# A change to a kernel

A Trainium2 kernel in raw Bass. Each change is traced through the code before it is run; then its result is given, and at the end why.

## The inputs

From the reference program:

~~~python
D_MODEL = 1024
BATCH = 1
SEQ = 256
DEPTH = 2
N_MIXERS = 2
N_RET = (DEPTH + 1) // 2
N_LRU = DEPTH // 2
RET_HEADS = D_MODEL // 256
RET_DK = 256
RET_DV = 2 * RET_DK
RET_QK_W = RET_HEADS * RET_DK
RET_V_W = RET_HEADS * RET_DV
RET_CHUNK = 128
ROPE_BASE = 10000.0
LRU_WIDTH = 1536
LRU_BLOCK = 256
LRU_BLOCKS = LRU_WIDTH // LRU_BLOCK
LRU_CONV = 4
LRU_C = 8.0
D_FF = ((8 * D_MODEL // 3 + 255) // 256) * 256
NORM_EPS = 1e-6
DEPTH_2 = 1
GRID_W = 64
CTX_LEN = 256
D_SSD = D_MODEL
SSD_HEADDIM = 64
SSD_HEADS = D_SSD // SSD_HEADDIM
SSD_GROUPS = 4
SSD_HEADS_PER_GROUP = SSD_HEADS // SSD_GROUPS
SSD_STATE = 128
CONV_W = 5
CHUNK = 128
CONV_DIM = D_SSD + 2 * SSD_GROUPS * SSD_STATE
D_FOURIER = D_MODEL // 2
FOURIER_GROUPS = 4
FOURIER_CH = D_FOURIER // FOURIER_GROUPS
D_MIX = D_SSD + D_FOURIER
D_PROJ = D_SSD + CONV_DIM + 2 * SSD_HEADS + D_FOURIER
N_EXPERT_GROUPS = 4
EXPERTS_PER_GROUP = 8
N_EXPERTS = N_EXPERT_GROUPS * EXPERTS_PER_GROUP
TOP_K_INNER = 2
def setup_inputs(seed=0):
    out = dict(first_inputs(seed))
    for name, value in second_inputs(seed + 1).items():
        if name != "x":
            out[name + "_2"] = value
    return out
def setup_inputs(seed=0):
    import zlib
    import numpy as np
    out = dict(_drawn_inputs(seed))
    spreads = {}
    factors = {'lru_gate_b': 14.461,
     'ctx_2': 4.232,
     'norm1_2': 2.885,
     'conv_b_2': 8.0,
     'd_skip_2': 200.0,
     'ssd_norm_2': 3.546,
     'b_rg_2': 21.957,
     'b_re_2': 18.345,
     'norm2_2': 3.251}
    for name, (base, spread) in spreads.items():
        noise = np.random.default_rng([zlib.crc32(name.encode()), seed]).standard_normal(out[name].shape)
        drawn = base * np.exp(spread * noise) if base else spread * noise
        out[name] = jnp.asarray(drawn.astype(out[name].dtype))
    for name, factor in factors.items():
        out[name] = (out[name] * factor).astype(out[name].dtype)
    return out
~~~

## The kernel

This version passes the check below. Parts that the changes do not touch are left out, as marked.

~~~python
from contextlib import ExitStack
import numpy as np
import concourse.bass as bass
from concourse import mybir
F32 = mybir.dt.float32
I32 = mybir.dt.int32
ALU = mybir.AluOpType
ACT = mybir.ActivationFunctionType
AX_X = mybir.AxisListType.X
P = 128
T = 256
D = 1024
KD = D // P
EPS = 1e-6
HEADS, DK, DV = 4, 256, 512
KV = HEADS * DV // P
LW = 1536
KL = LW // P
LCONV = 4
LPAD = LCONV - 1
FF = 2816
KF = FF // P
SH, SP_, SG_, SN = 16, 64, 4, 128
KX, KB = D // P, SG_ * SN // P
CONV = 5
CPAD = CONV // 2
ND = 2 * SH
FG = 4
NG, NJ, FE = 4, 8, 512
NE = NG * NJ
KE = FE // P
CAP = 64
UNIT = 4096
BPU = UNIT // P
RING = 6
ROT = 6
STAT, MODB = 6, 7
_VEC = [("norm_g", 8 * KD), ("lconv_w", LCONV * KL), ("lconv_b", KL), ("lgate_b", 2 * KL), ("a_param", KL),
# ... lines 39 to 45 left out
NVEC = _n
STREAM = [("mod", 0, 2), ("ret_q", 0, 2), ("ret_k", 0, 2), ("ret_g", 0, 4), ("ret_v", 0, 4), ("ret_out", 0, 4),
# ... lines 48 to 56 left out
DENSE = _n
EXPERT_UNITS = 3 * NE
BODY = 12
TILE, _seq = {}, []
def _tiles(name, n):
    _seq.extend((name, i) for i in range(n))
# ... lines 63 to 78 left out
TURN_LAG = 3
# ... lines 80 to 92 left out
def head_order():
    yield "cb", 0
    yield "row", 0
    yield "row", 1
    for h in range(SH):
        if h + 2 < SH:
            if (h + 2) % 4 == 0:
                yield "cb", (h + 2) // 4
            yield "row", h + 2
        yield "y", h
# ... lines 103 to 113 left out
def two_blocks(nc, a, out):
    ctx = ExitStack()
    with ctx:
        def sb(name, shape, dt=F32):
            return ctx.enter_context(nc.sbuf_tensor(name, shape, dt))
        def sem(name):
            return ctx.enter_context(nc.semaphore(name))
        ps = ctx.enter_context(nc.psum_tensor("ps", [P, 8, 512], F32))
        ring = [sb(f"ring{s}", [P, UNIT]) for s in range(RING)]
        X = sb("X", [P, KD, T])
# ... lines 124 to 139 left out
        HM = sb("HM", [P, 2 * KD, T])
        SQ = sb("SQ", [P, KD, T])
        work = sb("work", [P, 13888])
        H, M = HM[:, 0:KD, :], HM[:, KD:2 * KD, :]
# ... lines 144 to 146 left out
        def cut(v, *dims):
            if len(dims) == 1:
                return v
            if len(dims) == 2:
                return v.rearrange("p (a b) -> p a b", b=dims[1])
            return v.rearrange("p (a b c) -> p a b c", b=dims[1], c=dims[2])
        def at(off, *dims, of=None):
            return cut((work if of is None else of)[:, off:off + int(np.prod(dims))], *dims)
        def col(name, i=0, n=1, rows=P):
            return vec[0:rows, VOFF[name][0] + i:VOFF[name][0] + i + n]
# ... lines 157 to 171 left out
        def r_tiles(i, n=1):
            return M[:, i:i + n, :] if i < KD else lr_tail[:, i - KD:i - KD + n, :]
# ... lines 174 to 202 left out
        rt = at(704, 24, 64)
        S2, SGb, SGt = at(2240, 2, T), at(2752, 2, T), at(3264, 2, T)
        xg = at(3776, KD, P)
        gs, hs, hT = at(4800, FE), at(5312, FE), at(6848, KE, P)
# ... lines 207 to 211 left out
        s = {n: sem(n) for n in (
# ... lines 213 to 217 left out
            "m_ready", "even_head", "y_ready", "exp_arg", "exp_ready", "msk_ready", "route_ready", "moe_init",
            "eq_ready", "sel_ready", "gath_full", "xg_ready", "sc_full", "sc_free", "gu_full", "gs_ready",
            "hs_ready", "ht_full", "ht_ready", "y_full", "yp_ready", "out_done", "dve_step", "act_step")}
        def bank(t):
            return ps[:, t % ROT, :]
        def await_room(pe, t):
            if t >= ROT:
                pe.wait_ge(bank_read[t % ROT], t // ROT)
        def await_full(eng, t):
            eng.wait_ge(bank_full[t % ROT], t // ROT + 1)
        def await_read(eng, t):
            eng.wait_ge(bank_read[t % ROT], t // ROT + 1)
        NORMS = [("h", 0), ("x", 0), ("h", 1), ("x", 1), ("h", 2), ("x", 2), ("h", 3), ("x", 3), ("h", 4), ("h", 5),
                 ("h", 6), ("h", 7), ("h", 8)]
        def await_norm(eng, n):
            kind, i = NORMS[n]
            eng.wait_ge(s["h_ready"] if kind == "h" else s["x_ready"], (KD if kind == "h" else 4) * (i + 1))
# ... lines 235 to 243 left out
            def expert_round(r):
                with sp.Fori(0, EXPERT_UNITS // BODY) as b:
                    for j in range(BODY):
                        u = DENSE + j
                        sp.wait_ge(slot_used[u % RING], b * (BODY // RING) + r * (EXPERT_UNITS // RING) + u // RING)
                        sp.dma_start(ring[u % RING][:, :], a["experts"][bass.ds(b * BODY + j, 1)]
                                     .rearrange("u p n -> (u p) n")).then_inc(slot_full[u % RING], 16)
# ... lines 251 to 275 left out
        def _(pe):
            left = []
            def weights(name, i):
                u = UNIT_AT[name, i]
                pe.wait_ge(slot_full[u % RING], 16 * (u // RING + 1))
                if 0 < u < DENSE - 1:
                    left.append(slot_used[(u - 1) % RING])
                return ring[u % RING]
            def mm(o, l, r, start, stop, inc=None):
                i = pe.matmul(o, l, r, start=start, stop=stop)
                if left:
                    assert inc is None
                    i.then_inc(left.pop(), 1)
                elif inc is not None:
                    i.then_inc(inc, 1)
# ... lines 291 to 304 left out
            def modulation(i):
                w = weights("mod", i)
                if i == 0:
                    pe.wait_ge(s["csil_ready"], 1)
                for m in range(4):
                    for c in range(KD):
                        b = m * KD + c
                        mm(ps[:, MODB, (4 * i + m) * 2:(4 * i + m) * 2 + 2], w[:, b * P:(b + 1) * P], csil[:, c, :],
                           c == 0, c == KD - 1, s["mod_full"] if m == 3 and c == KD - 1 else None)
            def norm_sums(squares):
                for j in range(4):
                    squares(j)
                    for c in (2 * j, 2 * j + 1):
                        mm(ps[:, STAT, 0:T], ones[:, :], SQ[:, c, :], c == 0, c == KD - 1,
                           s["stats_full"] if c == KD - 1 else None)
            def squares_of_input(i):
                return lambda j: pe.wait_ge(s["sq_ready"], 4 * i + j + 1)
            def squares_of_tiles(name):
                return lambda j: await_read(pe, TILE[name, j])
            def h_tiles(i):
                return lambda c: pe.wait_ge(s["h_ready"], KD * i + c + 1)
            def turned(t, srcs, last=True):
                for n, src in enumerate(srcs):
                    i = pe.transpose(bank(t)[:, n * P:(n + 1) * P], src, ident[:, :])
                i.then_inc(bank_full[t % ROT], 1)
# ... lines 330 to 344 left out
            def scores(h):
                t = TILE[f"s{h}", 0]
                await_room(pe, t)
                pe.wait_ge(s["rope_done"], 4 + h + 1)
                for c in range(2):
                    mm(bank(t)[:, 0:T], k[:, 2 * h + c, 0:P], q[:, 2 * h + c, :], c == 0, c == 1)
                for c in range(2):
                    mm(bank(t)[:, T:T + P], k[:, 2 * h + c, P:T], q[:, 2 * h + c, P:T], c == 0, c == 1,
                       bank_full[t % ROT] if c == 1 else None)
            def values(h):
                await_read(pe, TILE[f"s{h}", 0])
                await_read(pe, TILE["v", 2 * h + 1])
                t0, t1 = TILE[f"o{h}", 0], TILE[f"o{h}", 1]
                await_room(pe, t0)
                mm(bank(t0), sT[:, h % 2, 0:P], v[:, 0, h * DV:(h + 1) * DV], True, True, bank_full[t0 % ROT])
                await_room(pe, t1)
                mm(bank(t1), sT[:, h % 2, P:T], v[:, 0, h * DV:(h + 1) * DV], True, False)
                mm(bank(t1), sT[:, h % 2, T:T + P], v[:, 1, h * DV:(h + 1) * DV], False, True, bank_full[t1 % ROT])
            def turn_head(h):
                for tau in range(2):
                    t = TILE[f"t{h}", tau]
                    await_room(pe, t)
                    await_read(pe, TILE[f"o{h}", tau])
                    turned(t, [on[:, (2 * h + tau) % 4, c * P:(c + 1) * P] for c in range(4)])
# ... lines 369 to 380 left out
            def ffn(layer, i):
                gemm(f"ffn_in{layer}", f"ffn_in{layer}", 2 * KF, KD, lambda c: H[:, c, :], h_tiles(i))
                gemm(f"ffn_out{layer}", f"ffn_out{layer}", KD, KF, lambda c: hidden[:, c, :],
                     lambda c: await_read(pe, TILE[f"ffn_in{layer}", c // 2 * 2 + 1]))
# ... lines 385 to 416 left out
            def turn(m):
                pe.wait_ge(s["wt_ready"], m + 1)
                t = TILE["turn", m]
                await_room(pe, t)
                blocks = [wctx[:, m % 2, 0:P], wctx[:, m % 2, P:T]]
                if m < KX:
                    blocks += [xs_lat[:, m, 0:P], xs_lat[:, m, P:T]]
                turned(t, blocks)
# ... lines 425 to 435 left out
                mm(bank(t)[0:ND, :], wdt[:, c, :], hcat[:, c, :], c == 0, c == KD - 1,
                   bank_full[t % ROT] if c == KD - 1 else None)
            for m in range(KB):
                gemm("ssd_c", "ssd_in", 1, KD, lambda c: hcat[:, c, T:2 * T], per=1, first_block=m * KD,
                     first_tile=KX + KB + m)
                if m < TURN_LAG:
                    turn(KX + KB - TURN_LAG + m)
            gemm("ssd_z", "ssd_z", KX, KD, lambda c: hcat[:, c, T:2 * T])
            gemm("ssd_f", "ssd_f", FG, KD, lambda c: hcat[:, c, T:2 * T])
            t = TILE["dt_tok", 0]
            await_room(pe, t)
            pe.wait_ge(s["dt_ready"], 1)
            for n, src in enumerate((a_lat[:, 0:P], a_lat[:, P:T], dtx[:, T:T + P], dtx[:, T + P:2 * T],
                                     dtx[:, 0:P], dtx[:, P:T])):
                i = pe.transpose(bank(t)[:, n * ND:(n + 1) * ND], src, ident[0:ND, 0:ND])
            i.then_inc(bank_full[t % ROT], 1)
            pe.wait_ge(s["xw_ready"], 4)
            await_read(pe, TILE["turn", KX + KB - 1])
            await_read(pe, TILE["turn", KX + KB - 2])
            for g in range(SG_):
                t = TILE["state", g]
                await_room(pe, t)
                for d in range(2):
                    for tau in range(2):
                        mm(bank(t)[:, d * 256:(d + 1) * 256], b_tok[:, tau, g * P:(g + 1) * P],
                           xw[:, 2 * d + tau, g * 256:(g + 1) * 256], tau == 0, tau == 1,
                           bank_full[t % ROT] if d == 1 and tau == 1 else None)
            pe.wait_ge(s["wt_ready"], KX + 2 * KB)
            for kind, i in head_order():
                if kind == "cb":
                    t = TILE["cb", i]
                    await_room(pe, t)
                    for j in range(2):
                        mm(bank(t)[:, j * T:(j + 1) * T], b_lat[:, i, j * P:(j + 1) * P], c_lat[:, i, :], True, True,
                           bank_full[t % ROT] if j == 1 else None)
                elif kind == "row":
                    t = TILE["row", i]
                    await_room(pe, t)
                    for d in range(2):
                        n = d * SH + i
                        mm(bank(t)[:, d * T:(d + 1) * T], ident[0:ND, n:n + 1].to_broadcast([ND, P]), a_lat[:, :], True,
                           True, bank_full[t % ROT] if d == 1 else None)
                else:
                    t = TILE["y", i // 2]
                    if i % 2 == 0:
                        await_room(pe, t)
                    if i == 0:
                        await_read(pe, TILE["state", 2])
                        await_read(pe, TILE["state", 3])
                    pe.wait_ge(s["m_ready"], i + 1)
                    rows = slice((i % 2) * SP_, (i % 2 + 1) * SP_)
                    xh = [xs_tok[:, 2 + j, i * SP_:(i + 1) * SP_] for j in range(2)]
                    dm, par = decm[:, i % 2], i % 2
                    state_of = h0[:, i // 4, :]
                    lo = (i % 4) * SP_
                    mm(bank(t)[rows, 0:T], xh[0], dm[:, 0, 0:T], True, False)
                    mm(bank(t)[rows, 0:P], xh[0], dm[:, 0, T:T + P], False, False)
                    mm(bank(t)[rows, P:T], xh[1], dm[:, 1, 0:P], False, False)
                    mm(bank(t)[rows, 0:T], xh[1], dm[:, 1, P:P + T], False, False)
                    mm(bank(t)[rows, 0:T], state_of[:, lo:lo + SP_], ce[:, par, 0:T], False, False)
                    mm(bank(t)[rows, 0:T], state_of[:, 256 + lo:256 + lo + SP_], ce[:, par, T:2 * T], False, True,
                       bank_full[t % ROT] if i % 2 == 1 else s["even_head"])
            def fourier(g):
                t = TILE["dft", 3 * g]
                await_room(pe, t)
                if g == 0:
                    await_read(pe, TILE["ssd_f", 1])
                    pe.wait_ge(s["ld_wfour"], 16)
                for tau in range(2):
                    mm(bank(t)[:, tau * 256:(tau + 1) * 256], mix[:, KX + g, tau * P:(tau + 1) * P], ccs, True, True,
                       bank_full[t % ROT] if tau == 1 else None)
                await_room(pe, t + 1)
                await_read(pe, t)
                for n, (tau, part, tab) in enumerate(((0, 0, clx), (1, 0, clx), (0, 1, slx), (1, 1, slx))):
                    lo = tau * 256 + part * P
                    mm(bank(t + 1)[:, 0:T], zz[:, g % 2, lo:lo + P], tab[:, tau, :], n == 0, n == 3,
                       bank_full[(t + 1) % ROT] if n == 3 else None)
                await_room(pe, t + 2)
                await_read(pe, t + 1)
                mm(bank(t + 2)[:, 0:T], wfour[:, g, :], spec[:, g % 2, :], True, True, bank_full[(t + 2) % ROT])
            fourier(0)
            norm_sums(squares_of_input(6))
            for g in range(1, FG):
                fourier(g)
            gemm("mix_out", "mix_out", KD, KX + FG, lambda c: mix[:, c, :],
                 lambda c: pe.wait_ge(s["h_ready"], KD * 6 + c + 1) if c < KX else await_read(pe, TILE["dft", 3 * (c - KX) + 2]))
            norm_sums(squares_of_input(7))
            pe.wait_ge(s["ld_route"], 16)
            pe.wait_ge(s["h_ready"], KD * 8)
            t = TILE["route", 0]
            for tau in range(2):
                for half in range(2):
                    tt = TILE["t_tok", 2 * tau + half]
                    await_room(pe, tt)
                    turned(tt, [H[:, 4 * half + c, tau * P:(tau + 1) * P] for c in range(4)])
            await_room(pe, t)
            for tau in range(2):
                for c in range(KD):
                    mm(bank(t)[:, tau * 64:tau * 64 + NG + NE], H[:, c, tau * P:(tau + 1) * P], wroute[:, c, :],
                       c == 0, c == KD - 1, bank_full[t % ROT] if tau == 1 and c == KD - 1 else None)
            t = TILE["route", 1]
            await_room(pe, t)
            pe.wait_ge(s["msk_ready"], 1)
            mm(bank(t)[:, 0:NE], upper[:, :], msk[:, 0, :], True, True)
            mm(bank(t)[:, NE:2 * NE], ones[:, :], msk[:, 0, :], True, False)
            mm(bank(t)[:, NE:2 * NE], upper[:, :], msk[:, 1, :], False, True)
            mm(bank(t)[:, 2 * NE:3 * NE], ones[:, :], msk[:, 0, :], True, False)
            mm(bank(t)[:, 2 * NE:3 * NE], ones[:, :], msk[:, 1, :], False, True, bank_full[t % ROT])
            for j in range(4):
                await_read(pe, TILE["t_tok", j])
            pe.wait_ge(s["route_ready"], 1)
            pe.wait_ge(s["moe_init"], 1)
            n_rounds = pe.value_load(rounds[0:1, 0:1], min_val=1, max_val=T // CAP)
            def scatter(use0, n0, par):
                for part in range(4):
                    pe.wait_ge(s["sc_free"], use0 + (n0 + part + 1))
                    for m in range(2):
                        c = 2 * part + m
                        i = pe.matmul(ps[:, 6 + (n0 + part) % 2, m * T:(m + 1) * T], yp[:, c * P:(c + 1) * P],
                                      SGt[:, par, :], start=True, stop=True)
                    i.then_inc(s["sc_full"], 1)
            def gather(par, count):
                pe.wait_ge(s["sel_ready"], count)
                for c in range(KD):
                    for tau in range(2):
                        i = pe.matmul(ps[:, 2 + c // 4, (c % 4) * P:(c % 4 + 1) * P],
                                      t_tok[:, tau, c * P:(c + 1) * P], S2[:, par, tau * P:(tau + 1) * P],
                                      start=tau == 0, stop=tau == 1)
                i.then_inc(s["gath_full"], 1)
            gather(0, 1)
            with pe.Fori(0, n_rounds) as r:
                with pe.Fori(0, EXPERT_UNITS // BODY) as b:
                    turns = r * (EXPERT_UNITS // BODY) + b
                    for par in range(2):
                        pair = turns * 2 + par
                        def expert_weights(j):
                            u = DENSE + 6 * par + j
                            pe.wait_ge(slot_full[u % RING], turns * (16 * BODY // RING) + 16 * (u // RING + 1))
                            left.append(slot_used[(u - 2) % RING])
                            return ring[u % RING]
                        pe.wait_ge(s["xg_ready"], pair * 2 + 2)
                        for up in range(2):
                            w = expert_weights(2 * up), expert_weights(2 * up + 1)
                            for c in range(KD):
                                for e in range(2):
                                    mm(ps[e * CAP:(e + 1) * CAP, up, :], xg[:, c, e * CAP:(e + 1) * CAP],
                                       w[e][:, c * FE:(c + 1) * FE], c == 0, c == KD - 1,
                                       s["gu_full"] if e == 1 and c == KD - 1 else None)
                        pe.wait_ge(s["sc_free"], turns * 10 + (5 * par + 1))
                        for tau in range(2):
                            i = pe.transpose(ps[:, 6 + 5 * par % 2, tau * P:(tau + 1) * P],
                                             SGb[:, par, tau * P:(tau + 1) * P], ident[:, :])
                        i.then_inc(s["sc_full"], 1)
                        gather(1 - par, pair + 2)
                        pe.wait_ge(s["hs_ready"], pair + 1)
                        for c in range(KE):
                            i = pe.transpose(ps[:, 0, c * P:(c + 1) * P], hs[:, c * P:(c + 1) * P], ident[:, :])
                        i.then_inc(s["ht_full"], 1)
                        pe.wait_ge(s["yp_ready"], pair + 1)
                        scatter(turns * 10, 5 * par + 1, 1 - par)
                        pe.wait_ge(s["ht_ready"], pair + 1)
                        w = expert_weights(4), expert_weights(5)
                        for c in range(KE):
                            for half in range(2):
                                for e in range(2):
                                    lo = c * D + half * 512
                                    mm(ps[e * CAP:(e + 1) * CAP, 4 + half, :], hT[:, c, e * CAP:(e + 1) * CAP],
                                       w[e][:, lo:lo + 512], c == 0, c == KE - 1,
                                       s["y_full"] if e == 1 and c == KE - 1 and half == 1 else None)
            pe.wait_ge(s["yp_ready"], n_rounds * (NE // 2) + 1)
            scatter(n_rounds * (5 * NE // 2), 0, 1)
            norm_sums(squares_of_input(8))
        @block.scalar
        def _(act):
            steps = [0]
            def fn(o, i, f, inc=None, **kw):
                x = act.activation(o, i, f, **kw)
                if inc is not None:
                    x.then_inc(inc, 1)
                return x
            def settle(x):
                x.then_inc(s["act_step"], 1)
                steps[0] += 1
                act.wait_ge(s["act_step"], steps[0])
            def read(t, o, f=ACT.Copy, cols=512, **kw):
                await_full(act, t)
                fn(o, bank(t)[:, 0:cols], f, bank_read[t % ROT], **kw)
            def pairs(v, j):
                return v[:, 2 * j:2 * j + 2, :].rearrange("p a b -> p (a b)")
            def squares(src, ready):
                for j in range(4):
                    ready(j)
                    fn(pairs(SQ, j), pairs(src, j), ACT.Square, s["sq_ready"])
            def inv_rms(n):
                act.wait_ge(s["stats_full"], n + 1)
                if n:
                    await_norm(act, n - 1)
                settle(fn(lnb[:, :], ps[:, STAT, 0:T], ACT.Ln, scale=1.0 / D, bias=col("eps")))
                fn(rstd[:, :], lnb[:, :], ACT.Exp, s["rstd_ready"], scale=-0.5)
            def mixer_out(name):
                for j in range(4):
                    t = TILE[name, j]
                    await_full(act, t)
                    fn(pairs(M, j), bank(t), ACT.Copy)
                    fn(pairs(SQ, j), bank(t), ACT.Square, bank_read[t % ROT])
            def x_after(i):
                return lambda j: act.wait_ge(s["x_ready"], 4 * i + j + 1)
            act.wait_ge(s["ld_vec"], 16)
            fn(csil[:, :, :].rearrange("p a b -> p (a b)"), col("c", 0, 2 * KD), ACT.Silu, s["csil_ready"])
            act.wait_ge(s["ld_x"], 16)
            squares(X, lambda j: None)
            inv_rms(0)
            act.wait_ge(s["lsp_dve"], 1)
            fn(lsp[:, 0, :], lsp[:, 0, :], ACT.Exp, s["lsp_act"], scale=-1.0)
            act.wait_ge(s["lsp_dve"], 2)
            fn(lsp[:, 2, :], lsp[:, 1, :], ACT.Ln, s["lsp_act"])
            for j in range(8):
                read(TILE["g", j], pairs(sg, j), ACT.Silu)
            for j in range(8):
                h, tau = divmod(j, 2)
                read(TILE["v", j], v[:, tau, h * DV:(h + 1) * DV])
            for j in range(2 * HEADS):
                act.wait_ge(s["omv_ready"], j + 1)
                settle(fn(oln[:, j:j + 1], omv[:, j, 1:2], ACT.Ln, bias=col("eps")))
                fn(ors[:, j:j + 1], oln[:, j:j + 1], ACT.Exp, s["ors_ready"], scale=-0.5)
            mixer_out("ret_out")
            inv_rms(1)
            squares(X, x_after(0))
            inv_rms(2)
            def ffn(layer):
                for j in range(KF // 2):
                    tg, tu = TILE[f"ffn_in{layer}", 2 * j], TILE[f"ffn_in{layer}", 2 * j + 1]
                    if j >= 2:
                        await_read(act, tu - 4)
                    read(tg, act2[:, j % 2, :], ACT.Silu)
                mixer_out(f"ffn_out{layer}")
            ffn(0)
            inv_rms(3)
            squares(X, x_after(1))
            inv_rms(4)
            act.wait_ge(s["pads_zero"], 1)
            for j in range(KL // 2):
                t = TILE["lru_u", j]
                await_full(act, t)
                fn(upad[:, 2 * j:2 * j + 2, LPAD:], cut(bank(t), 2, T), ACT.Copy, bank_read[t % ROT])
            for j in range(KL // 2):
                read(TILE["lru_y", j], pairs(gy, j), ACT.Gelu_apprx_tanh)
            for n in range(KL // 2):
                for gate in range(2):
                    t = TILE["lru_gate", 2 * n + gate]
                    await_full(act, t)
                    for m in range(2):
                        i = 2 * n + m
                        o = (r_tiles(i) if gate == 0 else li[:, i:i + 1, :]).rearrange("p a b -> p (a b)")
                        fn(o, bank(t)[:, m * T:(m + 1) * T], ACT.Sigmoid, bank_read[t % ROT] if m == 1 else None,
                           bias=col("lgate_b", gate * KL + i))
            act.wait_ge(s["lsp_dve"], 3)
            for n in range(3):
                for i in range(4 * n, 4 * n + 4):
                    if i == 0:
                        await_read(act, TILE["lru_gate", KL - 1])
                        await_read(act, TILE["lru_gate", KL - 2])
                    fn(la[:, i, :], r_tiles(i)[:, 0, :], ACT.Exp, s["a_ready"] if i % 4 == 3 else None,
                       scale=nsp8[:, i:i + 1])
            for n in range(3):
                act.wait_ge(s["a_ready"], n + 1)
                for i in range(4 * n, 4 * n + 4):
                    fn(r_tiles(i)[:, 0, :], r_tiles(i)[:, 0, :], ACT.Tanh, s["th_ready"] if i % 4 == 3 else None,
                       scale=sp8[:, i:i + 1])
            for n in range(3):
                act.wait_ge(s["lsq_arg"], n + 1)
                u4 = uc[:, 4 * n:4 * n + 4, :].rearrange("p a b -> p (a b)")
                fn(u4, u4, ACT.Sqrt, s["lsq_ready"])
            mixer_out("lru_out")
            inv_rms(5)
# ... lines 711 to 720 left out
            def padded(m):
                t = TILE["ssd_in", m]
                await_full(act, t)
                if m >= 3:
                    act.wait_ge(s["conv_ready"], m - 2)
                if m < KX + KB:
                    fn(pad3[:, m % 3, :, CPAD:CPAD + T], cut(bank(t), 2, T), ACT.Copy, bank_read[t % ROT])
                else:
                    fn(pad3[:, m % 3, 1, CPAD:CPAD + T], bank(t)[:, 0:T], ACT.Copy, bank_read[t % ROT])
            def silu_tile(m):
                act.wait_ge(s["conv_ready"], m + 1)
                o = xs_lat[:, m, :] if m < KX else b_lat[:, m - KX, :] if m < KX + KB else c_lat[:, m - KX - KB, :]
                if m < KX + KB:
                    fn(wctx[:, m % 2, :], conv2[:, m % 2, 0, :], ACT.Silu)
                fn(o, conv2[:, m % 2, 1, :], ACT.Silu, s["wt_ready"])
            def turned_tile(m):
                t = TILE["turn", m]
                await_full(act, t)
                if m < KX:
                    fn(xs_tok[:, :, m * P:(m + 1) * P], cut(bank(t), 4, P), ACT.Copy, bank_read[t % ROT])
                else:
                    g = m - KX
                    fn(b_tok[:, :, g * P:(g + 1) * P], cut(bank(t)[:, 0:T], 2, P), ACT.Copy, bank_read[t % ROT])
# ... lines 744 to 788 left out
            def fourier(g):
                t = TILE["dft", 3 * g]
                read(t, zz[:, g % 2, :])
                read(t + 1, spec[:, g % 2, :], cols=T)
                read(t + 2, mix[:, KX + g, :], cols=T)
# ... lines 794 to 808 left out
            def gathered(count):
                act.wait_ge(s["gath_full"], count)
                for half in range(2):
                    fn(xg[:, 4 * half:4 * half + 4, :].rearrange("p a b -> p (a b)"), ps[:, 2 + half, :], ACT.Copy,
                       s["xg_ready"])
            gathered(1)
            with act.Fori(0, n_rounds) as r:
                with act.Fori(0, EXPERT_UNITS // BODY) as b:
                    for par in range(2):
                        pair = r * (NE // 2) + b * 2 + par
                        act.wait_ge(s["gu_full"], pair * 2 + 1)
                        fn(gs, ps[:, 0, :], ACT.Silu, s["gs_ready"])
                        act.wait_ge(s["ht_full"], pair + 1)
                        fn(hT[:, :, :].rearrange("p a b -> p (a b)"), ps[:, 0, :], ACT.Copy, s["ht_ready"])
                        gathered(pair + 2)
                        act.wait_ge(s["y_full"], pair + 1)
                        fn(yp, ps[:, 4:6, :].rearrange("p a b -> p (a b)"), ACT.Copy, s["yp_ready"])
            squares(X, x_after(4))
            inv_rms(12)
        @block.vector
        def _(dve):
            steps = [0]
            def settle(x):
                x.then_inc(s["dve_step"], 1)
                steps[0] += 1
                dve.wait_ge(s["dve_step"], steps[0])
            def tt(o, x, y, op, inc=None):
                i = dve.tensor_tensor(out=o, in0=x, in1=y, op=op)
                if inc is not None:
                    i.then_inc(inc, 1)
                return i
            def ts(o, x, s1, op0, s2=None, op1=None, inc=None):
                i = dve.tensor_scalar(o, x, s1, s2, op0, op1) if op1 is not None else dve.tensor_scalar(o, x, s1, None, op0)
                if inc is not None:
                    i.then_inc(inc, 1)
                return i
            def stt(o, x, sc, y, op0, op1, inc=None):
                i = dve.scalar_tensor_tensor(out=o, in0=x, scalar=sc, in1=y, op0=op0, op1=op1)
                if inc is not None:
                    i.then_inc(inc, 1)
                return i
            MUL, ADD, SUB, MAX, EQ = ALU.mult, ALU.add, ALU.subtract, ALU.max, ALU.is_equal
            def log1p_end(e, w, l, x, o):
                settle(ts(w, w, 1.0, SUB))
                settle(stt(o, w, 0.0, w, EQ, ADD))
                settle(dve.reciprocal(o, o))
                settle(tt(o, o, e, MUL))
                settle(tt(o, o, l, MUL))
                settle(stt(w, w, 0.0, e, EQ, MUL))
                settle(tt(o, o, w, ADD))
                settle(stt(o, x, 0.0, o, MAX, ADD))
            def normed(n, src, dst, gain, shift=None):
                dve.wait_ge(s["rstd_ready"], n + 1)
                for c in range(KD):
                    if shift is None:
                        stt(dst(c), src(c), gain(c), rstd[:, :], MUL, MUL, s["h_ready"])
                    else:
                        settle(stt(dst(c), src(c), gain(c), rstd[:, :], MUL, MUL))
                        ts(dst(c), dst(c), shift(c), ADD, inc=s["h_ready"])
            def add_normed(n, gain):
                dve.wait_ge(s["rstd_ready"], n + 1)
                for j in range(4):
                    for c in (2 * j, 2 * j + 1):
                        i = stt(M[:, c, :], M[:, c, :], gain(c), rstd[:, :], MUL, MUL)
                    settle(i)
                    x2 = X[:, 2 * j:2 * j + 2, :]
                    tt(x2, x2, M[:, 2 * j:2 * j + 2, :], ADD, s["x_ready"])
            def gain_of(i):
                return lambda c: col("norm_g", i * KD + c)
# ... lines 878 to 902 left out
            def decayed(h):
                t = TILE[f"s{h}", 0]
                await_full(dve, t)
                tt(sT[:, h % 2, :], bank(t)[:, 0:384], decay[:, h, :], MUL, bank_read[t % ROT])
# ... lines 907 to 916 left out
            def gated(h):
                for tau in range(2):
                    t = TILE[f"t{h}", tau]
                    await_full(dve, t)
                    if h == 0:
                        for j in range(8):
                            await_read(dve, TILE["g", j])
                    g4 = sg[:, 4 * h:4 * h + 4, tau * P:(tau + 1) * P]
                    tt(g4, g4, cut(bank(t), 4, P), MUL, bank_read[t % ROT])
# ... lines 926 to 930 left out
            def ffn(layer):
                for j in range(KF // 2):
                    tg, tu = TILE[f"ffn_in{layer}", 2 * j], TILE[f"ffn_in{layer}", 2 * j + 1]
                    await_read(dve, tg)
                    await_full(dve, tu)
                    tt(hidden[:, 2 * j:2 * j + 2, :], cut(act2[:, j % 2, :], 2, T), cut(bank(tu), 2, T), MUL,
                       bank_read[tu % ROT])
# ... lines 938 to 951 left out
            def four(v, n):
                return v[:, 4 * n:4 * n + 4, :]
# ... lines 954 to 978 left out
            bm = col("b_mod", 0, 6 * KD).unsqueeze(2).to_broadcast([P, 6 * KD, 2])
            settle(tt(mod[:, :, :], ps[:, MODB, 0:12 * KD].rearrange("p (a b) -> p a b", b=2), bm, ADD))
            for n, (chunk, which, gain) in enumerate(((1, 1, "norm1"), (1, 0, "norm1"), (4, 0, "norm2"))):
                i = stt(coef[:, n, :], mod[:, chunk * KD:(chunk + 1) * KD, which], 1.0, col(gain, 0, KD), ADD, MUL)
# ... lines 983 to 1042 left out
            for d in range(2):
                for tau in range(2):
                    w16 = tok6[:, 4 + tau, d * SH:(d + 1) * SH].unsqueeze(2).to_broadcast([P, SH, SP_])
                    tt(cut(xw[:, 2 * d + tau, :], SH, SP_), cut(xs_tok[:, tau, :], SH, SP_), w16, MUL, s["xw_ready"])
            def y_out(pair):
                t = TILE["y", pair]
                await_full(dve, t)
                yx = xs_lat[:, pair, :]
                stt(yx, yx, col("d_skip", pair), bank(t)[:, 0:T], MUL, ADD, bank_read[t % ROT])
                await_read(dve, t)
                if pair == 0:
                    for j in range(4):
                        await_read(dve, TILE["ssd_z", j])
                tt(yx, yx, mix[:, pair, :], MUL, s["y_ready"])
            dve.wait_ge(s["ld_ssd"], 16)
            await_full(dve, TILE["state", SG_ - 1])
# ... lines 1059 to 1084 left out
                for j in range(2):
                    mid = T - j * P
                    stt(dm[:, j, 0:mid], dm[:, j, 0:mid], tok6[:, 2 + j, h:h + 1], cbx[:, j, 0:mid], MUL, MUL)
                    stt(dm[:, j, mid:384], dm[:, j, mid:384], tok6[:, 2 + j, SH + h:SH + h + 1], cbx[:, j, mid:384], MUL,
                        MUL, s["m_ready"] if j == 1 else None)
                if h % 2 == 0 and h >= 2:
                    y_out(h // 2 - 1)
            y_out(KX - 1)
            normed(10, lambda c: xs_lat[:, c, :], lambda c: mix[:, c, :], lambda c: col("ssd_norm", c))
            for j in range(4):
                t = TILE["mix_out", j]
                await_full(dve, t)
                for m in range(2):
                    c = 2 * j + m
                    stt(X[:, c, :], bank(t)[:, m * T:(m + 1) * T], mod[:, 2 * KD + c, 0:1], X[:, c, :], MUL, ADD,
                        bank_read[t % ROT] if m == 1 else None)
            normed(11, lambda c: X[:, c, :], lambda c: H[:, c, :], lambda c: coef[:, 2, c:c + 1],
                   lambda c: mod[:, 3 * KD + c, 0:1])
            dve.memset(macc[:, :, :], 0.0)
            dve.memset(yp, 0.0).then_inc(s["yp_ready"], 1)
            dve.memset(SGt[:, 0, :], 0.0).then_inc(s["sc_free"], 1)
            dve.memset(SGt[:, 1, :], 0.0).then_inc(s["sc_free"], 1)
            t = TILE["route", 0]
            await_full(dve, t)
            bias = col("b_route", 0, NG + NE).unsqueeze(1).to_broadcast([P, 2, NG + NE])
            tt(logits[:, :, :], cut(bank(t)[:, 0:128], 2, 64)[:, :, 0:NG + NE], bias, ADD, bank_read[t % ROT])
            await_read(dve, t)
            def wide(x, n):
                return x.unsqueeze(2).to_broadcast([P, 2, n])
            def reduce(o, x, op):
                return dve.tensor_reduce(o, x, AX_X, op)
            def first_max(o, x, top, tmp, n):
                settle(reduce(top, x, MAX))
                settle(tt(o, x, wide(top, n), EQ))
                settle(tt(o, o, col("desc", NJ - n, n).unsqueeze(1).to_broadcast([P, 2, n]), MUL))
                settle(reduce(tmp, o, MAX))
                settle(tt(o, o, wide(tmp, n), EQ))
            def r2(i):
                return rt[:, i, 0:2]
            def r2n(i, n):
                return cut(rt[:, i, 0:2 * n], 2, n)
            lg = logits[:, :, 0:NG]
            top, tmp, og = r2(2), r2(3), r2n(4, NG)
            first_max(og, lg, top, tmp, NG)
            tt(r2n(0, NG), lg, wide(top, NG), SUB, s["exp_arg"])
            pick = rt[:, 16, 0:64].rearrange("p (t j g) -> p t j g", t=2, g=NG)
            le = logits[:, :, NG:NG + NE].rearrange("p t (g j) -> p t j g", g=NG)
            for tau in range(2):
                i = tt(pick[:, tau], le[:, tau], og[:, tau:tau + 1, :].to_broadcast([P, NJ, NG]), MUL)
            settle(i)
            ls, o1, o2, ls2 = r2n(5, NJ), r2n(6, NJ), r2n(7, NJ), r2n(8, NJ)
            for tau in range(2):
                i = reduce(ls[:, tau, :], pick[:, tau], ADD)
            settle(i)
            first_max(o1, ls, r2(9), tmp, NJ)
            settle(stt(ls2, o1, -3.0e38, ls, MUL, ADD))
            first_max(o2, ls2, r2(10), tmp, NJ)
            tt(r2(13), r2(10), r2(9), SUB, s["exp_arg"])
            settle(tt(r2n(11, NJ), o1, o2, ADD))
            for tau in range(2):
                i = tt(cut(msk[:, tau, :], NG, NJ), og[:, tau, :].unsqueeze(2).to_broadcast([P, NG, NJ]),
                       r2n(11, NJ)[:, tau:tau + 1, :].to_broadcast([P, NG, NJ]), MUL,
                       s["msk_ready"] if tau == 1 else None)
            dve.wait_ge(s["exp_ready"], 2)
            settle(reduce(r2(12), r2n(1, NG), ADD))
            settle(ts(r2(15), r2(14), 1.0, ADD))
            settle(tt(r2(12), r2(12), r2(15), MUL))
            settle(dve.reciprocal(r2(17), r2(12)))
            settle(tt(r2(18), r2(17), r2(14), MUL))
            settle(tt(r2n(19, NJ), o1, wide(r2(17), NJ), MUL))
            settle(tt(r2n(20, NJ), o2, wide(r2(18), NJ), MUL))
            settle(tt(r2n(21, NJ), r2n(19, NJ), r2n(20, NJ), ADD))
            for tau in range(2):
                i = tt(cut(gw[:, tau, :], NG, NJ), og[:, tau, :].unsqueeze(2).to_broadcast([P, NG, NJ]),
                       r2n(21, NJ)[:, tau:tau + 1, :].to_broadcast([P, NG, NJ]), MUL)
            settle(i)
            t = TILE["route", 1]
            await_full(dve, t)
            dve.wait_ge(s["msk_ready"], 1)
            settle(stt(pos1[:, :, :], cut(bank(t)[:, 0:2 * NE], 2, NE), 1.0, msk[:, :, :], ADD, MUL))
            pP = posP[:, 0:NE // 2, :].rearrange("p a (t e) -> p t a e", t=2)
            gP = gateP[:, 0:NE // 2, :].rearrange("p a (t e) -> p t a e", t=2)
            for tau in range(2):
                ts(pP[:, tau], cut(pos1[:, tau, :], NE // 2, 2), 1.0, SUB)
                i = ts(gP[:, tau], cut(gw[:, tau, :], NE // 2, 2), 1.0, MUL)
            settle(i)
            ts(posP[:, NE // 2, :], posP[:, 0, :], float(CAP), SUB)
            settle(dve.tensor_copy(gateP[:, NE // 2, :], gateP[:, 0, :]))
            settle(reduce(rt[:, 22, 0:1], bank(t)[:, 2 * NE:3 * NE], MAX))
            settle(ts(rt[:, 22, 1:2], rt[:, 22, 0:1], float(CAP), ALU.is_gt, 1.0, ADD))
            for n in range(2, T // CAP):
                settle(stt(rt[:, 22, 1:2], rt[:, 22, 0:1], float(CAP * n), rt[:, 22, 1:2], ALU.is_gt, ADD))
            dve.tensor_copy(rounds[:, 0:1], rt[:, 22, 1:2]).then_inc(s["route_ready"], 1)
            dve.wait_ge(s["route_ready"], 1)
            ts(rt[:, 23, 0:1], rt[:, 22, 0:1], 1.0, MUL, inc=s["moe_init"])
            n_rounds = dve.value_load(rounds[0:1, 0:1], min_val=1, max_val=T // CAP)
            iota4 = iota[:, :].unsqueeze(1).to_broadcast([P, 4, CAP])
            def scatter_add(use0, n0):
                for part in range(4):
                    dve.wait_ge(s["sc_full"], use0 + (n0 + part + 1))
                    m2 = macc[:, 2 * part:2 * part + 2, :]
                    tt(m2, m2, cut(ps[:, 6 + (n0 + part) % 2, :], 2, T), ADD, s["sc_free"])
            def select(lo, par, count):
                pc = posP.rearrange("p a b -> p (a b)")[:, bass.ds(lo, 4)].unsqueeze(2).to_broadcast([P, 4, CAP])
                gc = gateP.rearrange("p a b -> p (a b)")[:, bass.ds(lo, 4)].unsqueeze(2).to_broadcast([P, 4, CAP])
                tt(cut(S2[:, par, :], 4, CAP), iota4, pc, EQ, s["eq_ready"])
                dve.wait_ge(s["eq_ready"], count)
                tt(cut(SGb[:, par, :], 4, CAP), cut(S2[:, par, :], 4, CAP), gc, MUL, s["sel_ready"])
            select(0, 0, 1)
            with dve.Fori(0, n_rounds) as r:
                with dve.Fori(0, EXPERT_UNITS // BODY) as b:
                    turns = r * (EXPERT_UNITS // BODY) + b
                    for par in range(2):
                        pair = turns * 2 + par
                        select(b * 8 + 4 * par + 4, 1 - par, pair + 2)
                        dve.wait_ge(s["gs_ready"], pair + 1)
                        dve.wait_ge(s["gu_full"], pair * 2 + 2)
                        tt(hs, gs, ps[:, 1, :], MUL, s["hs_ready"])
                        dve.wait_ge(s["sc_full"], turns * 10 + (5 * par + 1))
                        dve.tensor_copy(SGt[:, par, :], ps[:, 6 + 5 * par % 2, 0:T]).then_inc(s["sc_free"], 1)
                        scatter_add(turns * 10, 5 * par + 1)
                dve.wait_ge(s["sel_ready"], (r + 1) * (NE // 2) + 1)
                ts(posP.rearrange("p a b -> p (a b)"), posP.rearrange("p a b -> p (a b)"), float(CAP), SUB,
                   inc=s["moe_init"])
                dve.wait_ge(s["moe_init"], r + 2)
            scatter_add(n_rounds * (5 * NE // 2), 0)
            dve.wait_ge(s["sc_free"], n_rounds * (5 * NE // 2) + 6)
            for c in range(KD):
                stt(X[:, c, :], macc[:, c, :], mod[:, 5 * KD + c, 0:1], X[:, c, :], MUL, ADD,
                    s["x_ready"] if c % 2 == 1 else None)
            normed(12, lambda c: X[:, c, :], lambda c: H[:, c, :], lambda c: col("final", c))
def _units(x):
    n = -(-x.shape[1] // UNIT)
    if n * UNIT != x.shape[1]:
        x = np.concatenate([x, np.zeros((P, n * UNIT - x.shape[1]), x.dtype)], 1)
    return x.reshape(P, n, UNIT).transpose(1, 0, 2)
def _blocks(w, tiles=None):
    kt, mt = w.shape[0] // P, w.shape[1] // P
    x = w.reshape(kt, P, mt, P).transpose(1, 2, 0, 3)
    if tiles is not None:
        x = x[:, tiles]
    return _units(x.reshape(P, -1))
def _rows(w):
    return w.reshape(-1, P, w.shape[1]).transpose(1, 0, 2)
def _cols(x):
    return np.moveaxis(x.reshape(*x.shape[:-1], -1, P), -1, 0).reshape(P, -1)
def _constants():
    f = np.float32
    tok = np.arange(T)
    inv = (f(1.0) / (f(10000.0) ** (np.arange(DK // 2, dtype=f) / f(DK // 2)))).astype(f)
    ang = (tok.astype(f)[None, :] * inv[:, None]).astype(f).astype(np.float64)
    ret = np.zeros((P, 2560), f)
    ret[:, 0:512] = np.tile(np.cos(ang), 2)
    ret[:, 512:1024] = np.tile(np.sin(ang), 2)
    key, query = np.arange(P)[:, None], np.concatenate([tok, np.arange(P)])[None, :]
    for h in range(HEADS):
        lg = np.log1p(-np.exp2(-5.0 - h))
        rel = (query - key).astype(np.float64)
        ret[:, 1024 + 384 * h:1408 + 384 * h] = np.where(rel >= 0, np.exp(np.maximum(rel, 0) * lg), 0) * DK ** -0.5
    ssd = np.zeros((P, 2048), f)
    ch = 2 * np.pi * (np.outer(np.arange(P), np.arange(P)) % P) / P
    ssd[:, 0:P], ssd[:, P:256] = np.cos(ch), np.sin(ch)
    ln = 2 * np.pi * (np.outer(tok, tok) % T) / T
    norm = (T * P) ** -0.5
    for tau in range(2):
        ssd[:, 256 + T * tau:256 + T * (tau + 1)] = np.cos(ln[tau * P:(tau + 1) * P]) * norm
        ssd[:, 768 + T * tau:768 + T * (tau + 1)] = -np.sin(ln[tau * P:(tau + 1) * P]) * norm
    off = f(-1.0e30)
    for j in range(2):
        kk = np.arange(P)[:, None] + j * P
        fw, bw = (tok[None, :] if j == 0 else tok[None, P:]), (tok[None, :P] if j == 0 else tok[None, :])
        ssd[:, 1280 + 384 * j:1664 + 384 * j] = np.concatenate(
            [np.where(fw >= kk, f(0), off), np.where(bw <= kk, f(0), off)], 1)
    glob = np.concatenate([np.tile(np.arange(CAP, dtype=f), (P, 1)), np.eye(P, dtype=f),
                           np.triu(np.ones((P, P), f), 1)], 1)
    return ret, ssd, glob
def _layout(i):
    one = {n: np.asarray(x) for n, x in i.items()}
    wr = one["ret_w_in"][0]
    lo = 2 * HEADS * DK
    hv = HEADS * DV
    ffn_order = [t for j in range(KF // 2) for t in (2 * j, 2 * j + 1, KF + 2 * j, KF + 2 * j + 1)]
    gate = one["lru_gate_w"][0]
    gate_units = []
    for u in range(2):
        x = gate[:, 3 * u:3 * u + 3].reshape(2, 3, 2, P, 2, P)
        gate_units.append(_units(x.transpose(3, 1, 0, 4, 2, 5).reshape(P, -1)))
    wi = one["w_in_2"][0]
    z0, x0 = 0, D
    b0 = x0 + D
    c0 = b0 + SG_ * SN
    t0 = c0 + SG_ * SN
    f0 = t0 + ND
    parts = {
        "mod": _blocks(one["w_mod_2"][0]),
        "ret_q": _blocks(wr[:, 0:D]), "ret_k": _blocks(wr[:, D:lo]), "ret_g": _blocks(wr[:, lo + hv:]),
        "ret_v": np.concatenate([_units(_rows(wr[:, lo + h * DV:lo + (h + 1) * DV]).reshape(P, -1)) for h in range(HEADS)]),
        "ret_out": _blocks(one["ret_w_out"][0]),
        "lru_y": _blocks(one["lru_w_in"][0][:, 0:LW]), "lru_u": _blocks(one["lru_w_in"][0][:, LW:]),
        "lru_gate": np.concatenate(gate_units), "lru_out": _blocks(one["lru_w_out"][0]),
        "ssd_xs": _blocks(wi[:, x0:b0]), "ssd_b": _blocks(wi[:, b0:c0]), "ssd_c": _blocks(wi[:, c0:t0]),
        "ssd_z": _blocks(wi[:, z0:x0]), "ssd_f": _blocks(wi[:, f0:]), "mix_out": _blocks(one["w_out_2"][0]),
    }
    for layer in range(2):
        parts[f"ffn_in{layer}"] = _blocks(one["ffn_w_in"][layer], ffn_order)
        parts[f"ffn_out{layer}"] = _blocks(one["ffn_w_out"][layer])
    dense = np.concatenate([parts[name][first:first + n] for name, first, n in STREAM])
    experts = []
    for e in range(0, NE, 2):
        for name in ("w_eg_2", "w_eu_2", "w_ed_2"):
            experts += [_units(_rows(one[name][0, x]).reshape(P, -1)) for x in (e, e + 1)]
    vec = np.zeros((P, NVEC), np.float32)
    def put(name, x, rows=P):
        off, n = VOFF[name]
        vec[0:rows, off:off + n] = x
    put("norm_g", _cols(one["norm_g"]))
    put("lconv_w", _cols(one["lru_conv_w"][0]))
    put("lconv_b", _cols(one["lru_conv_b"][0]))
    put("lgate_b", _cols(one["lru_gate_b"][0].reshape(2, LW)))
    put("a_param", _cols(one["lru_a_param"][0]))
    put("b_mod", _cols(one["b_mod_2"][0]))
    put("norm1", _cols(one["norm1_2"][0]))
    put("conv_w", _cols(one["conv_w_2"][0]))
    put("conv_b", _cols(one["conv_b_2"][0]))
    put("d_skip", _cols(np.repeat(one["d_skip_2"][0], SP_)))
    put("ssd_norm", _cols(one["ssd_norm_2"][0]))
    put("norm2", _cols(one["norm2_2"][0]))
    put("final", _cols(one["final_norm_2"]))
    put("c", np.stack([_cols(one["c_2"][0]), _cols(one["c_ctx_2"])], 2).reshape(P, -1))
    put("b_route", np.broadcast_to(np.concatenate([one["b_rg_2"][0], one["b_re_2"][0].reshape(-1)]), (P, NG + NE)))
    put("dt_bias", one["dt_bias_2"][0].reshape(ND, 1), ND)
    put("a_log", one["a_log_2"][0].reshape(ND, 1), ND)
    put("eps", np.float32(EPS))
    put("desc", np.arange(NJ, 0, -1, dtype=np.float32))
    put("forward", np.ones((SH, 1), np.float32), SH)
    put("backward", (np.arange(ND) >= SH).astype(np.float32)[:, None], ND)
# ... lines 1321 to 1327 left out
def kernel(**inputs):
    from concourse import bacc
    from concourse.bass_utils import run_bass_kernel_spmd
    nc = bacc.Bacc("TRN2", target_bir_lowering=False, num_devices=1)
    arrays = {f"in_{n}": np.ascontiguousarray(x) for n, x in _layout(inputs).items()}
    dram = {n[3:]: nc.dram_tensor(n, x.shape, F32, kind="ExternalInput").ap() for n, x in arrays.items()}
    out = nc.dram_tensor("out", (P, KD, T), F32, kind="ExternalOutput").ap()
    two_blocks(nc, dram, out)
    y = run_bass_kernel_spmd(nc, [arrays], core_ids=[0]).results[0]["out"]
    return np.ascontiguousarray(y.transpose(2, 1, 0)).reshape(1, T, D)
~~~

## The check

Each version is built for the chip and then run in the instruction-level simulator with its race detector on. The run must end, and the outputs must be finite and agree with the reference within bounds. A version can fail by a data race, a semaphore race, a deadlock, NaN or inf, wrong values, a read of memory that it has not written, or a refusal by the build. The simulator fills memory that was never written with NaN and refuses most reads of bytes that still belong to an earlier tile.

## Change 1, to the kernel above

~~~diff
--- before.py
+++ after.py
@@ -548,7 +548,7 @@
             n_rounds = pe.value_load(rounds[0:1, 0:1], min_val=1, max_val=T // CAP)
             def scatter(use0, n0, par):
                 for part in range(4):
-                    pe.wait_ge(s["sc_free"], use0 + (n0 + part + 1))
+                    pe.wait_ge(s["sc_free"], use0 + (n0 + max(part, 1) + 1))
                     for m in range(2):
                         c = 2 * part + m
                         i = pe.matmul(ps[:, 6 + (n0 + part) % 2, m * T:(m + 1) * T], yp[:, c * P:(c + 1) * P],
@@ -575,15 +575,18 @@
                             return ring[u % RING]
                         pe.wait_ge(s["xg_ready"], pair * 2 + 2)
                         for up in range(2):
+                            if up:
+                                pe.wait_ge(s["yp_ready"], pair + 1)
+                                scatter(turns * 10, 5 * par, 1 - par)
                             w = expert_weights(2 * up), expert_weights(2 * up + 1)
                             for c in range(KD):
                                 for e in range(2):
                                     mm(ps[e * CAP:(e + 1) * CAP, up, :], xg[:, c, e * CAP:(e + 1) * CAP],
                                        w[e][:, c * FE:(c + 1) * FE], c == 0, c == KD - 1,
                                        s["gu_full"] if e == 1 and c == KD - 1 else None)
-                        pe.wait_ge(s["sc_free"], turns * 10 + (5 * par + 1))
+                        pe.wait_ge(s["sc_free"], turns * 10 + (5 * par + 5))
                         for tau in range(2):
-                            i = pe.transpose(ps[:, 6 + 5 * par % 2, tau * P:(tau + 1) * P],
+                            i = pe.transpose(ps[:, 6 + (5 * par + 4) % 2, tau * P:(tau + 1) * P],
                                              SGb[:, par, tau * P:(tau + 1) * P], ident[:, :])
                         i.then_inc(s["sc_full"], 1)
                         gather(1 - par, pair + 2)
@@ -591,8 +594,6 @@
                         for c in range(KE):
                             i = pe.transpose(ps[:, 0, c * P:(c + 1) * P], hs[:, c * P:(c + 1) * P], ident[:, :])
                         i.then_inc(s["ht_full"], 1)
-                        pe.wait_ge(s["yp_ready"], pair + 1)
-                        scatter(turns * 10, 5 * par + 1, 1 - par)
                         pe.wait_ge(s["ht_ready"], pair + 1)
                         w = expert_weights(4), expert_weights(5)
                         for c in range(KE):
@@ -1197,12 +1198,12 @@
                     for par in range(2):
                         pair = turns * 2 + par
                         select(b * 8 + 4 * par + 4, 1 - par, pair + 2)
+                        scatter_add(turns * 10, 5 * par)
                         dve.wait_ge(s["gs_ready"], pair + 1)
                         dve.wait_ge(s["gu_full"], pair * 2 + 2)
                         tt(hs, gs, ps[:, 1, :], MUL, s["hs_ready"])
-                        dve.wait_ge(s["sc_full"], turns * 10 + (5 * par + 1))
-                        dve.tensor_copy(SGt[:, par, :], ps[:, 6 + 5 * par % 2, 0:T]).then_inc(s["sc_free"], 1)
-                        scatter_add(turns * 10, 5 * par + 1)
+                        dve.wait_ge(s["sc_full"], turns * 10 + (5 * par + 5))
+                        dve.tensor_copy(SGt[:, par, :], ps[:, 6 + (5 * par + 4) % 2, 0:T]).then_inc(s["sc_free"], 1)
                 dve.wait_ge(s["sel_ready"], (r + 1) * (NE // 2) + 1)
                 ts(posP.rearrange("p a b -> p (a b)"), posP.rearrange("p a b -> p (a b)"), float(CAP), SUB,
                    inc=s["moe_init"])
~~~

### Trace

1. The diff by hunk.
 - PE `scatter`: part 0 now waits `sc_free` for one more count (`max(part, 1)`). Touches banks 6/7, `yp`, `SGt`.
 - PE loop: between `up == 0` and `up == 1`, a `yp_ready` wait and `scatter(turns * 10, 5 * par, 1 - par)` are added.
 - PE loop: the `SGb` transpose moves from use 5·par to use 5·par+4, with its bank and its `sc_free` wait.
 - PE loop: the old `yp_ready` wait and scatter (first use 5·par+1) before `ht_ready` are removed.
 - DVE loop: `scatter_add(turns * 10, 5 * par)` now sits right after `select`. The `SGt` copy comes after `hs`, at use 5·par+4, with `sc_full` wait 5·par+5.

2. Numbering of uses. With p = pair, the base is 5p, since turns·10 + 5·par = 5p. PE uses of banks 6/7 in pair p are scatter parts 5p..5p+3, then the transpose at 5p+4. DVE drains in the same order: `scatter_add` parts 5p..5p+3, then the copy at 5p+4. `sc_free` starts at 2 from the two `SGt` memsets, so after use u is drained it is u+3. `sc_full` after use u is u+1.
 DVE waits for `use0 + (n0 + part + 1)` = 5p+part+1 and, for the copy, 5p+5. Both are exactly the count of the use being drained.

3. Do both sides name the same bank? turns·10 is even, so parity comes from the constant.
 - par 0: parts 0..3 use banks 6,7,6,7; the transpose uses `6 + (0+4)%2` = 6.
 - par 1: parts 5..8 use banks 7,6,7,6; the transpose uses `6 + 9%2` = 7.
 The DVE expressions `6 + (n0 + part) % 2` and `6 + (5 * par + 4) % 2` are identical. Pair 2 restarts at use 10, bank 6, after use 9 in bank 7. The alternation has no break, at a round edge or at the tail (use 80·n_rounds, even).

4. Can PE overwrite a bank still being read? Use u must follow the drain of use u-2, that is `sc_free` >= u+1.
 - Part 0: waits 5p+2, stricter than 5p+1.
 - Part 1: waits 5p+2. Parts 2 and 3: 5p+3 and 5p+4.
 - Transpose: `turns * 10 + (5 * par + 5)` = 5p+5.
 All meet the need. While DVE reads one bank PE writes only the other, so the collision that the Trainium skill's PSUM page describes for one bank and quadrant does not arise. Earlier use of bank 6 as `STAT` ends with ACT's `inv_rms(11)` read, and DVE reaches its memsets only after `rstd_ready` of `normed(11, ...)`. The `MODB` read is far earlier on DVE.

5. Question: the scatter of pair p reads `SGt[:, 1 - par, :]`, and its writer is now the immediately preceding use. Is it ordered? The writer is the copy at use 5(p-1)+4 = 5p-1, after which `sc_free` is 5p+2. Plain numbering would have waited only 5p+1 at part 0, one short; `max(part, 1)` makes it 5p+2.
 - p=0: waits 2, both memsets, reading zeros in `SGt[1]` and zeros in `yp`.
 - p=1: waits 7; pair 0's copy to `SGt[0]` brings 2+5 = 7, and `1 - par` = 0 selects it.
 - p=15: waits 77 = 2+75; it reads `SGt[0]`, from p=14.
 - Tail: `scatter(n_rounds * (5 * NE // 2), 0, 1)` waits 80n+2, precisely after the last copy, which wrote `SGt[1]`.
 The RAW is covered on every trip.

6. WAR on `SGt`. The copy in pair p writes `SGt[par]`; its last reader was the scatter of pair p-1. DVE waited for `sc_full` of that pair's fourth part inside `scatter_add`, earlier in its own stream. The scatter of pair p itself reads the other half. No overlap.

7. `yp`. The scatter of pair p needs the product of pair p-1. ACT's increment for pair p-1 makes `yp_ready` p+1 (memset gives 1), which is what the moved wait demands. The next write of `yp` follows `y_full` p+1, incremented by a matmul issued after the scatter; the Trainium skill's TensorE page says matmuls start and complete in program order. The removed wait also protected banks 4/5 against ACT's read of pair p-1. Moved earlier, it still precedes the down matmuls.

8. `SGb` and `S2`. The transpose reads `SGb[par]`, written by `select` for pair p, which PE saw through `gather(par, p + 1)` in pair p-1 (or `gather(0, 1)` before the loop). In pair p+1 `select` rewrites `SGb[par]`, after DVE waited `sc_full` 5p+5 in pair p. `S2[1 - par]`, rewritten at pair p, was read by the gather of pair p-2; DVE has since waited `gu_full` 2(p-1)+2, incremented later on PE. Pair 1 rewrites `S2[0]`, read before the loop, after `gu_full` 2 in pair 0.

9. Does the new order lock up? Pair p:
 - DVE: `select` with no outside wait, then parts, then `gs_ready`, `gu_full` 2p+2, `hs`, `sc_full` 5p+5, copy.
 - PE: up=0 matmuls, `yp_ready` p+1, parts, up=1 matmuls, `sc_free` 5p+5, transpose, gather, `hs_ready`, `ht`, down matmuls.
 - ACT: `gu_full` 2p+1, `gs`, `ht_full`, `hT`, gathered, `y_full`, `yp`.
 PE's parts need DVE's drains, and DVE is already there. `sc_free` 5p+5 needs use 5p+2 drained, which DVE does before `hs`. `gs` depends only on up=0. `hs` needs up=1, which PE reaches without DVE passing `hs`. DVE's copy needs the transpose, which PE issues before it waits for `hs_ready`. Part 0 of pair p+1 needs the copy of pair p, which waits on nothing later. No cycle for p=0, a middle pair, or p=15.

10. Weight slots. Could the scatter disturb `left`? `expert_weights` for up=1 is called after the scatter; the two entries of up=0 were popped by its first two `mm` calls, at c=0 where `inc` is None. The scatter uses `pe.matmul` directly, so it pops nothing. Releases come slightly later, but in `expert_round` SP waits only on `slot_used`, and PE's new waits depend only on ACT and DVE.

11. Banks 0..3 and the staging tiles. Bank 0 is rewritten by the `hs` transposes after `hs_ready`, which implies `gs`. Bank 1 in pair p follows `hs_ready` of p-1. `hs` is rewritten after `gu_full` 2p+2, later on PE than the transposes of p-1. `xg` is rewritten after `gath_full`, behind up=1. None of these waits moved.

12. `macc`. Each part's read-modify-write on DVE recurs after five uses. Its `sc_full` wait follows PE's wait on `sc_free` covering uses up to 5p+part-2, hence the write at 5p+part-5. The memset of `macc` precedes the `SGt` memsets whose counts PE awaits. The tail wait `n_rounds * (5 * NE // 2) + 6` equals 2+80n+4, so the final read of `macc` is complete, and `norm_sums(squares_of_input(8))` on bank 6 comes behind that through `x_ready`. Sum check: pair 0 adds zero, pairs 1.. add the previous product, and the tail adds the last one. Every pair counts once with its own gates.

13. Operands: the same instructions with the same shapes; `max(part, 1)` is a Python integer, and the semaphore expressions keep their register-plus-constant form. The left-out lines are not touched by the moved code.

14. Weighing. No fault was found. The riskiest access is the scatter's read of `SGt[1 - par]` right after the copy that writes it, and `pe.wait_ge(s["sc_free"], use0 + (n0 + max(part, 1) + 1))` closes it exactly, at the tail too. The forecast is that the check is passed.

Verdict before the run: it passes the check (chance of passing: 94 in 100).

### Result

The version passed the check.

## Why change 1 passed

A near version failed with a data race:

~~~text
RaceCondition: Single-core race (core 0)
READ(work) without proper synchronization with prior op WRITE(work) which is DVE instruction #649, but this READ is only synchronized with DVE instructions through #648.
Prior Instruction I-6341 : DVE TensorCopy wait:S[sc_full]>=R[DVE_tmp_6338] out=[dt.float32@work_set+3264:[[13888, 128], [1, 256]]] in=[dt.float32@ps_set+3072:[[4096, 128], [1, 256]]]  update:S[sc_free]++1
[cut]
~~~

From that version to this one:

~~~diff
--- before.py
+++ after.py
@@ -549,5 +549,5 @@
             def scatter(use0, n0, par):
                 for part in range(4):
-                    pe.wait_ge(s["sc_free"], use0 + (n0 + part + 1))
+                    pe.wait_ge(s["sc_free"], use0 + (n0 + max(part, 1) + 1))
                     for m in range(2):
                         c = 2 * part + m
~~~

The riskiest place is part 0 of each scatter. The change puts the `SGt` copy at use 5·pair+4, directly before the next pair's part 0, which reads that copy as its operand. `sc_free` starts at 2 from the two memsets, so the copy of pair p−1 brings it to 5p+2. The bank alone needs only 5p+1 at part 0. `use0 + (n0 + max(part, 1) + 1)` waits for 5p+2, so it covers both the bank and the copy.

The near version has `part + 1` and waits for 5p+1, a count reached before the copy. Its message names a DVE TensorCopy to `work_set+3264`, which is `SGt[:, 0, :]`, from `ps_set+3072`, which is bank 6: the par 0 copy. The unordered read is therefore the par 1 scatter. In pair 1 it waits for 6 where 7 is needed. The message's "#649" against "through #648" says that the read is ordered only up to the DVE instruction before the copy.

The rule comes from the code's own counts and the message: here the `sc_free` wait must include the increment of the copy whose data is read. The other orders, for `yp`, `S2`, `SGb`, `macc` and the banks, hold by the printed waits.

On a chip. No chip run of this version is shown, and a pass in the simulator leaves that open.

The trace in hindsight. The forecast was right. Step 5 decided it: it found that plain numbering is one short at part 0 and that `max(part, 1)` supplies the missing count, at p=1 (7), at p=15 (77) and at the tail (80n+2). The near version's race confirms that this count is needed. Step 4's remark on ACT's `inv_rms(11)` rests on left-out lines. The pass settles, for the simulator, the doubts about deadlock in step 9 and about bank alternation in steps 3 and 4.

To carry over. When a copy is moved in a shared ring of uses so that its consumer becomes the very next use, check that the consumer waits for the copy's own increment or a later compute increment of the same engine, since the wait for bank room two uses back is one count short.
